# A change to a kernel

A Trainium2 kernel in raw Bass. Each change is traced through the code before it is run; then its result is given, and at the end why.

## The inputs

From the reference program:

~~~python
D_MODEL = 1024
BATCH = 1
SEQ = 512
DEPTH = 2
N_MIXERS = 4
D_FF = 2816
NORM_EPS = 1e-6
N_SUBLAYERS = 3
N_ADA = 3 * N_SUBLAYERS
POOL_WINDOWS = (2, 4, 8, 16)
POOL_GROUP = D_MODEL // len(POOL_WINDOWS)
POOL_MAX_W = max(POOL_WINDOWS)
FOX_HEADS = 16
FOX_HEAD_DIM = D_MODEL // FOX_HEADS
FOX_BLOCK = 128
S5_GROUP = 16
S5_GROUPS = D_MODEL // S5_GROUP
S5_STATE = 64
S5_DT_MIN = 1e-3
S5_DT_MAX = 1e-1
CONV_WIDTH = 3
LAYERS_PER_MIXER = tuple(len(range(m, DEPTH, N_MIXERS)) for m in range(N_MIXERS))
HEAD_DIM = 64
A_HEADS = 8
B_HEADS = 4
DILATED_CONFIGS = ((128, 1), (512, 4), (2048, 16))
MAX_WINDOW = 2048
Q_BLOCK = 128
A_WIDTH = A_HEADS * HEAD_DIM
B_QK_WIDTH = B_HEADS * 2 * HEAD_DIM
B_V_WIDTH = B_HEADS * 2 * HEAD_DIM
ATTN_IN = 3 * A_WIDTH + 2 * B_QK_WIDTH + B_V_WIDTH
ATTN_OUT = A_WIDTH + B_V_WIDTH
ATTN_SPLITS = (A_WIDTH, 2 * A_WIDTH, 3 * A_WIDTH, 3 * A_WIDTH + B_QK_WIDTH, 3 * A_WIDTH + 2 * B_QK_WIDTH)
LRU_WIDTH = D_MODEL
LRU_BLOCKS = 8
def setup_inputs(seed=0):
    out = dict(first_inputs(seed))
    for name, value in second_inputs(seed + 1).items():
        if name != "x":
            out[name + "_2"] = value
    return out
def setup_inputs(seed=0):
    import zlib
    import numpy as np
    out = dict(_drawn_inputs(seed))
    spreads = {}
    factors = {'norm_g': 3.893,
     'pool_scale': 3.228,
     'fox_q_gain': 8.0,
     'fox_k_gain': 8.0,
     'attn_norm_2': 3.626,
     'a_q_norm_2': 32.708,
     'a_k_norm_2': 40.372,
     'b_q_norm_2': 7.292,
     'b_k_norm_2': 7.352,
     'b_sub_norm_2': 157.857,
     'b_lam_q1_2': 32.448,
     'b_lam_k1_2': 200.0,
     'rec_norm_2': 20.439,
     'rec_conv_b_2': 13.783,
     'rec_gate_a_b_2': 58.646,
     'rec_gate_x_b_2': 57.278,
     'ffn_norm_2': 18.45,
     'ffn_conv_b_2': 31.924}
    for name, (base, spread) in spreads.items():
        noise = np.random.default_rng([zlib.crc32(name.encode()), seed]).standard_normal(out[name].shape)
        drawn = base * np.exp(spread * noise) if base else spread * noise
        out[name] = __import__('jax').numpy.asarray(drawn.astype(out[name].dtype))
    for name, factor in factors.items():
        out[name] = (out[name] * factor).astype(out[name].dtype)
    return out
~~~

## The kernel

This version passes the check below. Parts that the changes do not touch are left out, as marked.

~~~python
from contextlib import ExitStack, nullcontext
import numpy as np
import concourse.bass as bass
from concourse import mybir
F32, F32R, BF16, I32 = mybir.dt.float32, mybir.dt.float32r, mybir.dt.bfloat16, mybir.dt.int32
ALU = mybir.AluOpType
ACT = mybir.ActivationFunctionType
S, D, KT = 512, 1024, 8
DFF, FFN2 = 2816, 3072
NSUB = 6
ADA = 3 * D
EPS = 1e-6
RING = 4
HEADS, HD = 16, 64
# ... lines 15 to 20 left out
KT_AT = (0, 4, 7, 9)
T_PLAIN = ((4, True), (5, False), (6, False), (7, True), (4, False))
T_COMBINED = ((4, True), (5, True), (6, False))
COMBINED = 4
# ... lines 25 to 40 left out
def make_plan(upto=None):
# ... lines 42 to 62 left out
    for kind, f in seq:
        st = dict(f, kind=kind, **at)
        plan.append(st)
        add = dict(c=0, g=0, n=0, x=0, e=0, cv=0, q=0, a=0, o=0)
        if kind == "start":
            add.update(g=2, x=6)
        elif kind == "norm":
            add.update(g=1, n=1)
# ... lines 71 to 73 left out
                add["g"] += ng + 2
                add["e"] += ng
                add["x"] += 6
                if f["conv"] is not None:
                    add["cv"] += ng
# ... lines 79 to 85 stand in the diff
            add.update(c=8, g=2, x=6)
        elif kind == "rec":
            add.update(c=8 + 2 + 8, g=2 + 4 + 2, o=KT)
        elif kind == "finish":
            add.update(g=2)
        for k, v in add.items():
            at[k] += v
    for st, after in zip(plan, plan[1:] + [None]):
# ... lines 94 to 97 left out
def build(nc, A, out, upto=None):
    plan, NCH = make_plan(upto)
    ctx = ExitStack()
    with ctx:
        def sb(name, shape, dt=F32, at=None):
            return (at or ctx).enter_context(nc.sbuf_tensor(name, shape, dt))
        def sem(name):
            return ctx.enter_context(nc.semaphore(name))
        raw = sb("raw", [128, RING, 1024])
        wh = sb("wh", [128, RING, 1024], F32R)
        wl = sb("wl", [128, RING, 1024], F32R)
        X = sb("X", [128, KT, S])
        HH = sb("HH", [128, KT, S], F32R)
        HL = sb("HL", [128, KT, S], F32R)
        with ExitStack() as hidden:
# ... lines 113 to 118 stand in the diff
            WK = sb("WK", [128, 4, S], F32, temps)
            SG = sb("SG", [128, 2, S], F32, temps)
            PR = sb("PR", [128, 2, S], F32, temps)
            HT = sb("HT", [128, 2, S], F32, temps)
            bands = sb("bands", [128, 1280], F32, temps)
        PTS = sb("PTS", [128, 20, 128])
        TBa = sb("TBa", [128, 2, 1280])
        TBb = sb("TBb", [128, 1280])
        par = sb("par", [128, NCOL])
        ident = sb("ident", [128, 128])
        identb = sb("identb", [128, 128], BF16)
        maskb = sb("maskb", [128, 128], BF16)
# ... lines 131 to 136 stand in the diff
        lam = sb("lam", [128, 8])
        gains = sb("gains", [128, 8])
        NM = sb("NM", [128, 4, 4])
        Z = sb("Z", [128, 4, 4])
        rz = sb("rz", [128, 4, 4])
        SZ = sb("SZ", [128, 2, 4])
        QB = arena[:, 0:4096].rearrange("p (k t) -> p k t", k=KT)
        KB = arena[:, 4096:8192].rearrange("p (k t) -> p k t", k=KT)
        VB = arena[:, 8192:12288].rearrange("p (k c) -> p k c", k=4)
# ... lines 146 to 148 left out
        ada_tiles = [acc[:, 1, 1024:2048], acc[:, 1, 2048:3072], piece[:, 0:1024]]
        accf = acc[:, :, :].rearrange("p a c -> p (a c)")
        SP_ = accf[:, 0:5120].rearrange("p (s c) -> p s c", s=4)
        OT = accf[:, 5120:6144].rearrange("p (s q w) -> p s q w", s=2, q=4)
# ... lines 153 to 155 left out
        ZT = arena[:, 0:4096].rearrange("p (a c) -> p a c", a=4)
# ... lines 157 to 171 left out
        PS = [ctx.enter_context(nc.psum_tensor(f"PS{i}", [128, 4, 512], F32)) for i in range(2)]
# ... lines 173 to 182 left out
        raw_full = [sem(f"raw_full{r}") for r in range(RING)]
        ada0_in = [sem(f"ada0_in{i}") for i in range(8)]
        ada_in = [sem(f"ada_in{i}") for i in range(ADA_RING)]
        bias_in = [sem(f"bias_in{i}") for i in range(4)]
        hi_done, lo_done, chunk_used, bank_free = (sem(n) for n in (
            "hi_done", "lo_done", "chunk_used", "bank_free"))
        par_in, x_in, bands_in, const_done = (sem(n) for n in (
            "par_in", "x_in", "bands_in", "const_done"))
        cond_done, ada0_step, ada_step = (sem(n) for n in ("cond_done", "ada0_step", "ada_step"))
        xt_done, x_ready, sq_ready, sq_added, sq_used, mean_ready = (sem(n) for n in (
            "xt_done", "x_ready", "sq_ready", "sq_added", "sq_used", "mean_ready"))
        seed_ready, root_ready, rb_ready = (sem(n) for n in (
            "seed_ready", "root_ready", "rb_ready"))
        ht_done, hh_done, h_ready, vec_step, act_step = (sem(n) for n in (
            "ht_done", "hh_done", "h_ready", "vec_step", "act_step"))
        gate_act, act_hi, a_ready, conv_base, tap_done, prod = (sem(n) for n in (
# ... lines 199 to 204 stand in the diff
            "score_done", "s_ready", "p_ready", "tr_done", "pt_act", "pt_vec"))
        pv_done, pv_read, sub_normed, o_turned, o_hi, o_ready = (sem(n) for n in (
            "pv_done", "pv_read", "sub_normed", "o_turned", "o_hi", "o_ready"))
        bias_masked, rz_ready, combined, sub_summed, o_copied = (sem(n) for n in (
            "bias_masked", "rz_ready", "combined", "sub_summed", "o_copied"))
        lam_dot, lam_exp, sp_neg, sp_exp = (sem(n) for n in (
            "lam_dot", "lam_exp", "sp_neg", "sp_exp"))
        mixed, mixed_all, pooled = (sem(n) for n in ("mixed", "mixed_all", "pooled"))
        rc_base, rc_tap, rc_conv, rc_hi, rc_ready = (sem(n) for n in (
            "rc_base", "rc_tap", "rc_conv", "rc_hi", "rc_ready"))
        gate_used, gates_done, tanh_done, exp_done, t_read, root_done = (sem(n) for n in (
            "gate_used", "gates_done", "tanh_done", "exp_done", "t_read", "root_done"))
        ix_done, y_done, gelu_ready, y_prod, y_hi = (sem(n) for n in (
            "ix_done", "y_done", "gelu_ready", "y_prod", "y_hi"))
        out_rows, out_vec, out_act, out_done = (sem(n) for n in (
            "out_rows", "out_vec", "out_act", "out_done"))
        def P(name, i=0, n=1):
            c = COL[name] + i
            return par[:, c:c + n]
# ... lines 224 to 231 left out
        def _(sp):
# ... lines 233 to 235 left out
            sp.dma_start(bones[:, :], A["bones"]).then_inc(par_in, 16)
            sp.dma_start(condb, A["params"][0:1, NCOL + NBAND:].broadcast_to((128, D))).then_inc(par_in, 16)
# ... lines 238 to 249 left out
            if rounds > 1:
                with sp.Fori(1, rounds) as i:
                    for r in range(RING):
                        sp.wait_ge(lo_done, i * RING + (r + 1 - RING))
                        load(i * RING + r, r)
            for c in range(max(rounds, 1) * RING, NCH):
                sp.wait_ge(lo_done, c + 1 - RING)
# ... lines 257 to 260 left out
            for a in range(4):
                sp.wait_ge(out_vec if a % 2 else out_act, a // 2 + 1)
                sp.dma_start(rows[:, a, 512:D], XOUT[:, a, 512:D]).then_inc(out_done, 16)
            sp.wait_ge(out_done, 80)
        @block.gpsimd
        def _(pl):
            pl.memset(ones[:, :], 1.0).then_inc(const_done, 1)
# ... lines 268 to 272 left out
            for st in plan:
                if st["kind"] == "attend":
                    if st["fox"]:
                        pl.wait_ge(cum_done, 1)
                        pl.dma_start(negcum, HT[0:HEADS, 0, :]).then_inc(cum_out, 16)
                        pl.wait_ge(cum_out, 16)
                    for i in range(PAIRS):
# ... lines 280 to 284 left out
                        for u in range(2):
                            h, slot = 2 * i + u, 2 * (pair % 2) + u
                            if st["fox"]:
                                for qt in range(4):
                                    w = 128 * (qt + 1)
                                    pl.dma_start(TB[slot][:, SEG[qt]:SEG[qt + 1]],
                                                 negcum[h:h + 1, 0:w].broadcast_to((128, w))).then_inc(bias_in[slot], 16)
# ... lines 292 to 312 left out
        def _(act):
            at = dict(split=0)
            F = nc.scalar.activation
            def split(c, dc=0):
                r = c % RING
                act.wait_ge(raw_full[r], dc * 4 + 16 * (c // RING + 1))
                if c >= RING:
                    act.wait_ge(chunk_used, dc + (c + 1 - RING))
                F(wh[:, r, :], raw[:, r, :], ACT.Copy).then_inc(hi_done, 1)
            def split_until(n):
                while at["split"] < min(n, NCH):
                    split(at["split"])
                    at["split"] += 1
            def split_loop(n, dc):
                for c in range(at["split"], at["split"] + n):
                    split(c, dc)
            act.wait_ge(par_in, 80)
# ... lines 330 to 335 stand in the diff
            F(lam[:, 2:4], lam[:, 0:2], ACT.Exp).then_inc(lam_exp, 1)
            def square(nm, k):
                n = nm["n"]
                if k % 4 < 3:
                    act.wait_ge(x_ready, nm["x"] - 6 + (k // 4) * 3 + k % 4 + 1)
                else:
                    act.wait_ge(bank_free, nm["g"] - 1 + k // 4)
# ... lines 343 to 345 left out
                F(WK[:, slot, :], X[:, k, :], ACT.Square).then_inc(sq_ready, 1)
# ... lines 347 to 371 left out
            def hidden_group(st, e, g, c_end, cv, j, dt, it):
                act.wait_ge(chunk_used, c_end + it * 8)
                if st["conv"] is None:
                    F(SG[:, :, :], PS[g % 2][:, 0:2, :], ACT.Silu).then_inc(gate_act, 1)
                else:
                    for t in range(4):
# ... lines 378 to 383 left out
                        F(WK[:, t, :], PS[g % 2][:, t, :], ACT.Identity, bias=b, scale=w2).then_inc(conv_base, 1)
                    act.wait_ge(bank_free, g + 1 + it * 2)
                    F(SG[:, :, :], WK[:, 0:2, :], ACT.Gelu_apprx_tanh).then_inc(gate_act, 1)
                if st["conv"] is None:
                    act.wait_ge(bank_free, g + 1 + it * 2)
# ... lines 389 to 391 left out
                F(dst, PR[:, :, :], ACT.Copy).then_inc(act_hi, 1)
            for st in plan:
                kind, c, g = st["kind"], st["c"], st["g"]
                if kind == "norm":
                    n = st["n"]
                    act.wait_ge(mean_ready, n + 1)
                    F(st4[:, 1, :], st4[:, 0, :], ACT.Abs_reciprocal_sqrt).then_inc(seed_ready, 1)
                    split_until(c + RING)
                    for i in range(KT):
# ... lines 401 to 403 left out
                        else:
                            act.wait_ge(bank_free, g + 1)
# ... lines 406 to 408 left out
                        else:
                            F(HH[:, k, :], HT[:, k % 2, :], ACT.Copy).then_inc(hh_done, 1)
# ... lines 411 to 435 left out
                elif kind == "poolmix":
                    for part in range(2):
                        act.wait_ge(chunk_used, c + part + 1)
                        F(ZT[:, 0:2, 512 * part:512 * part + 512], PS[(g + part) % 2][:, 0:2, :], ACT.Copy).then_inc(mixed, 1)
                        split_until(c + part + 1 + RING)
                    for k in range(KT):
                        square(st["next"], k)
                elif kind == "project":
# ... lines 444 to 457 stand in the diff
                        q = st["q"] + i
                        for t in range(4):
                            F(dst[:, t, :], PS[g % 2][:, t, :], ACT.Copy).then_inc(act_step, 1)
# ... lines 461 to 466 stand in the diff
                            else:
                                act.wait_ge(bank_free, g + 1)
                            F(PR[:, :, :], SG[:, :, :], ACT.Abs_reciprocal_sqrt).then_inc(qk_root, 1)
                            split_until(c_end + RING + 2 + p)
                            if p == 0 or i == 3:
                                act.wait_ge(qk_done, 2 * q + p + 1)
                        c, g = c_end, g + 1
# ... lines 474 to 476 left out
                    act.wait_ge(chunk_used, c + 8)
                    F(VB[:, 2:4, 512:1024], PS[(g + 1) % 2][:, 2:4, :], ACT.Copy).then_inc(v_half, 1)
                    split_until(c + 8 + RING)
                elif kind == "attend":
                    p0, fox = st["a"] // 2, st["fox"]
                    for i in range(PAIRS + (2 if fox else 3)):
                        if 1 <= i < PAIRS:
                            pair_exp(p0 + i, i, (0, 1))
                        if 2 <= i <= PAIRS + 1 and plain(fox, i - 2):
                            act.wait_ge(pv_done, p0 + i - 1)
                            F(OT_flat(p0 + i - 2), attend_bank(6, g), ACT.Copy).then_inc(o_copied, 1)
                        if 1 <= i <= PAIRS:
# ... lines 489 to 492 left out
                            for r, (bank, mine) in enumerate(t_rounds(fox, i - 1)):
                                n = min(4, 10 * (1 + plain(fox, i - 1)) - m)
                                if mine:
                                    act.wait_ge(tr_done, before(b, 5, 3) + r + 1)
                                    F(PTS[:, m:m + n, :], attend_bank(bank, g)[:, 0:128 * n], ACT.Copy).then_inc(pt_act, 1)
# ... lines 498 to 500 left out
                        if 2 <= i <= PAIRS + 1:
                            b = p0 + i - 2
                            act.wait_ge(pv_read, b + 1)
                            if plain(fox, i - 2):
                                F(HH[:, i - 2, :], OT_flat(b), ACT.Copy).then_inc(o_hi, 1)
# ... lines 506 to 513 left out
                elif kind == "rec":
# ... lines 515 to 519 left out
                    def rec_hi(t):
                        act.wait_ge(rc_conv, t + 1)
                        F(AH[:, t, :], WK[:, t % 4, :], ACT.Copy).then_inc(rc_hi, 1)
                    split_until(c + 4 + RING)
                    act.wait_ge(chunk_used, c + 4)
# ... lines 525 to 537 left out
                    for h in range(2):
                        cg, tiles = c0 + 8 + 5 * h, range(4 * h, 4 * h + 4)
# ... lines 540 to 560 left out
                        for t in tiles:
                            act.wait_ge(tanh_done, t + 1)
                            F(lru_r(t), lru_r(t), ACT.Exp, scale=sp4[:, 5, t:t + 1]).then_inc(exp_done, 1)
                        for t in tiles:
                            split_until(cg + 1 + RING + 1 + t % 4 // 2)
                            act.wait_ge(t_read, t + 1)
                            F(lru_t(t), lru_t(t), ACT.Sqrt).then_inc(root_done, 1)
                        split_until(cg + 5 + RING - 1)
                        act.wait_ge(chunk_used, cg + 5)
                        if h == 1:
                            for t in range(4):
                                act.wait_ge(y_done, t + 1)
                                act.wait_ge(y_prod, t + 1)
                                F(HH[:, t, :], gelu_at(0)[:, t, :], ACT.Copy).then_inc(y_hi, 1)
                        F(gelu_at(h), PS[g % 2][:, :, :], ACT.Gelu_apprx_tanh).then_inc(gelu_ready, 1)
                        act.wait_ge(gelu_ready, h + 1)
                        act.sem_inc(bank_free, 1)
                        split_until(cg + 5 + RING)
                        g += 1
                    for t in range(4, KT):
                        act.wait_ge(y_prod, t + 1)
                        F(HH[:, t, :], gelu_at(1)[:, t - 4, :], ACT.Copy).then_inc(y_hi, 1)
                elif kind == "finish":
                    for a in (0, 2):
                        act.wait_ge(xt_done, KT + 2 + a)
                        F(XOUT[:, a, 512:D], PS[(g + 1) % 2][:, a, :], ACT.Copy).then_inc(out_act, 1)
                elif kind == "start":
                    for k in range(KT):
                        act.wait_ge(xt_done, k + 1)
                        F(X[:, k, :], PS[k // 4][:, k % 4, :], ACT.Copy).then_inc(x_ready if k % 4 < 3 else bank_free, 1)
# ... lines 591 to 594 left out
        def _(dve):
            at = dict(split=0, step=0, ada=0)
            TT, TS, STT = nc.vector.tensor_tensor, nc.vector.tensor_scalar, nc.vector.scalar_tensor_tensor
            def link(ins):
                at["step"] += 1
                ins.then_inc(vec_step, 1)
                dve.wait_ge(vec_step, at["step"])
            def split(c, dc=0):
                r = c % RING
                dve.wait_ge(hi_done, dc + (c + 1))
                TT(wl[:, r, :], raw[:, r, :], wh[:, r, :].bitcast(F32), ALU.subtract).then_inc(lo_done, 1)
            def split_until(n):
                while at["split"] < min(n, NCH):
                    split(at["split"])
                    at["split"] += 1
            def rsqrt(y, v, t, last=None):
                link(TS(y.bitcast(I32), v.bitcast(I32), -0.5, RSQRT_SEED, ALU.mult, ALU.add))
                for i in range(3):
                    link(TT(t, v, y, ALU.mult))
                    link(STT(t, t, -0.5, y, ALU.mult, ALU.mult))
                    ins = STT(y, t, 1.5, y, ALU.add, ALU.mult)
# ... lines 616 to 619 left out
            def log1p_half(w, e, z, p):
                link(TS(z, e, 2.0, None, ALU.add))
                link(nc.vector.reciprocal(z, z))
                link(TT(w, e, z, ALU.mult))
                link(TT(z, w, w, ALU.mult))
                link(TS(p, z, LOG1P[-1], None, ALU.mult))
                for cc in LOG1P[-2::-1]:
# ... lines 627 to 633 stand in the diff
            TT(sp4[:, 0, :], sp4[:, 0, :], P("aparam", 0, KT), ALU.min).then_inc(sp_neg, 1)
            link(nc.vector.tensor_tensor_reduce(WK[:, 0, 0:64], P("lam", 0, 64), P("lam", 64, 64), 1.0, 0.0,
                                                ALU.mult, ALU.add, lam[:, 0:1]))
            nc.vector.tensor_tensor_reduce(WK[:, 0, 64:128], P("lam", 128, 64), P("lam", 192, 64), 1.0, 0.0,
                                           ALU.mult, ALU.add, lam[:, 1:2]).then_inc(lam_dot, 1)
            for i, (nm, f) in enumerate([("fq", 0.125), ("fk", 1.0), ("aq", 0.125), ("ak", 1.0), ("bq", 0.125),
                                         ("bk", 1.0), ("bsub", 1.0 - 0.2)]):
                TS(gains[:, i:i + 1], P(nm), f, None, ALU.mult)
            dve.wait_ge(sp_exp, 1)
            log1p_half(sp4[:, 2, :], sp4[:, 1, :], sp4[:, 3, :], sp4[:, 4, :])
            link(STT(sp4[:, 7, :], sp4[:, 2, :], 2.0, sp4[:, 6, :], ALU.mult, ALU.add))
            link(TS(sp4[:, 7, :], sp4[:, 7, :], 4.0, None, ALU.mult))
            link(TS(sp4[:, 5, :], sp4[:, 7, :], -2.0, None, ALU.mult))
            dve.wait_ge(lam_exp, 1)
            link(TT(lam[:, 4:5], lam[:, 3:4], lam[:, 2:3], ALU.subtract))
            link(TS(lam[:, 5:6], lam[:, 4:5], -0.2, None, ALU.add))
            def add_out(st, g, c_end, first, gate):
                dve.wait_ge(chunk_used, c_end)
                for t in range(4):
# ... lines 653 to 658 left out
                    ins.then_inc(x_ready if t < 3 else bank_free, 1)
# ... lines 660 to 681 left out
            def add_square(nm, k):
# ... lines 683 to 685 left out
                TT(WK[:, SUM_SLOT, :], WK[:, SUM_SLOT, :], WK[:, (k - 1) % 2, :], ALU.add).then_inc(sq_added, 1)
# ... lines 687 to 773 left out
            for st in plan:
# ... lines 775 to 856 left out
                elif kind == "poolmix":
                    gate, nm = mod[:, st["s"], 16:24], st["next"]
                    for part in range(2):
                        dve.wait_ge(chunk_used, c + part + 1)
# ... lines 861 to 863 left out
                        dve.sem_inc(bank_free, 1)
                        split_until(c + part + 1 + RING)
                    for k in range(KT):
                        dve.wait_ge(pooled, k + 1)
                        x = X[:, k, :]
                        STT(x, PS[(g + 2 + k // 4) % 2][:, k % 4, :], gate[:, k:k + 1], x, ALU.mult, ALU.add)\
                            .then_inc(x_ready if k % 4 < 3 else bank_free, 1)
                        if 1 <= k < KT - 1:
                            add_square(nm, k)
                elif kind == "project":
                    gate = None if st["gate"] is None else mod[:, st["gate"], 16:24]
                    split_until(c + 4 + RING)
# ... lines 876 to 903 stand in the diff
                                .then_inc(qk_var if p == 0 else bank_free, 1)
                            dve.wait_ge(qk_root, 2 * q + p + 1)
                            y, t = PR[:, :, :], WK[:, 2 * p:2 * p + 2, :]
                            link(TT(t, SG[:, :, :], y, ALU.mult))
                            link(STT(t, t, -0.5, y, ALU.mult, ALU.mult))
                            link(STT(t, t, 1.5, y, ALU.add, ALU.mult))
                            d = dst[:, 2 * p:2 * p + 2, :]
                            STT(d, d, gain, t, ALU.mult, ALU.mult).then_inc(qk_done, 1)
# ... lines 912 to 914 left out
                    dve.wait_ge(chunk_used, c + 4)
                    nc.vector.tensor_copy(VB[:, :, 0:512], PS[g % 2][:, :, :]).then_inc(bank_free, 1)
# ... lines 917 to 919 left out
                    dve.wait_ge(chunk_used, c + 8)
                    nc.vector.tensor_copy(VB[:, 0:2, 512:1024], PS[(g + 1) % 2][:, 0:2, :]).then_inc(v_half, 1)
                    dve.wait_ge(v_half, 2 if st["fox"] else 4)
                    dve.sem_inc(bank_free, 1)
                    split_until(c + 8 + RING)
                elif kind == "attend":
                    p0, fox = st["a"] // 2, st["fox"]
                    for i in range(PAIRS + (2 if fox else 3)):
# ... lines 928 to 939 left out
                        if 2 <= i <= PAIRS + 1:
                            b = p0 + i - 2
                            dve.wait_ge(pv_done, b + 1)
                            if plain(fox, i - 2):
                                o = OT_flat(b)
                                dve.wait_ge(o_copied, before(b + 1, 1, 0))
                                TT(o, o, attend_bank(7, g), ALU.mult).then_inc(pv_read, 1)
# ... lines 947 to 976 left out
                elif kind == "rec":
# ... lines 978 to 1013 left out
                    for h in range(2):
                        cg = c0 + 8 + 5 * h
                        split_until(cg + 1 + RING)
                        for t in range(4 * h, 4 * h + 5):
                            if t < 4 * h + 4:
# ... lines 1019 to 1022 left out
                                STT(lru_a(t), lru_r(t), 1.0, lru_t(t), ALU.add, ALU.mult).then_inc(t_read, 1)
# ... lines 1024 to 1039 left out
                        for t in range(4):
# ... lines 1041 to 1043 left out
                            TT(gel, lru_i(4 * h + t), gel, ALU.mult).then_inc(y_prod, 1)
# ... lines 1045 to 1047 left out
                elif kind == "finish":
                    for a in (1, 3):
                        dve.wait_ge(xt_done, KT + 2 + a)
                        nc.vector.tensor_copy(XOUT[:, a, 512:D], PS[(g + 1) % 2][:, a, :]).then_inc(out_vec, 1)
        @block.tensor
        def _(pe):
            MM = nc.tensor.matmul
            def unit(c, half, g, operands, first, last, dc=0, swap=False, lo_after=None, signal=None):
                r = c % RING
                if half == 0:
                    pe.wait_ge(lo_done, dc + (c + 1))
                def weights(part, j):
                    return part[:, r, 512 * half + 128 * j:512 * half + 128 * j + 128]
                if lo_after:
                    for j in range(4):
                        MM(PS[g % 2][:, j, :], weights(wh, j), operands(j)[0], start=first, stop=False)
                        MM(PS[g % 2][:, j, :], weights(wl, j), operands(j)[0], start=False, stop=False)
                    pe.wait_ge(*lo_after)
                    for j in range(4):
                        mm = MM(PS[g % 2][:, j, :], weights(wh, j), operands(j)[1], start=False, stop=last)
                else:
                    for j in range(4):
                        xh, xl = operands(j)
                        if swap:
                            w = slice(512 * half, 512 * half + 512)
                            trio = ((xh, wh[:, r, w]), (xh, wl[:, r, w]), (xl, wh[:, r, w]))
                        else:
                            trio = ((weights(wh, j), xh), (weights(wh, j), xl), (weights(wl, j), xh))
                        for i, (l, x) in enumerate(trio):
                            mm = MM(PS[g % 2][:, j, :], l, x, start=(first and i == 0), stop=(last and i == 2))
                if half == 1:
# ... lines 1079 to 1085 stand in the diff
                    lo_after = None
                    for s_, v in (ready(k) if ready else ()):
                        if k == 0 and s_ is h_ready and not swap:
                            lo_after = (s_, v)
# ... lines 1090 to 1096 stand in the diff
                for _ in range(n):
                    MM(PS[g % 2][:, 3, :], identb[:, :], maskb[:, :].unsqueeze(1).broadcast_to((128, 4, 128)),
                       start=True, stop=True, skip_group_check=True)
            def square_sums(nm, slot):
                if slot == SUM_SLOT:
# ... lines 1102 to 1104 left out
                for a in range(4):
                    mm = MM(PS[nm["g"] % 2][:, 0, a:a + 1], WK[:, slot, 128 * a:128 * a + 128], ones[:, 0:1],
                            start=(slot == SUM_SLOT and a == 0), stop=(slot == LAST_SLOT), skip_group_check=True)
                if slot == LAST_SLOT:
                    mm.then_inc(sq_used, 1)
            def turn_back(g, half):
                pe.wait_ge(bank_free, g - 1 + half)
                for a in range(4):
                    for k in range(4):
                        mm = nc.tensor.transpose(PS[(g + half) % 2][:, a, 128 * k:128 * k + 128],
                                                 X[:, 4 * half + k, 128 * a:128 * a + 128], ident[:, :])
                    if half or a == 3:
                        mm.then_inc(xt_done, 1)
            def tilewise(st, c, g, nt, operand, ready=None):
                nm = st["next"]
                pe.wait_ge(bank_free, g - 1)
                for b in range(4 * nt):
                    j, k, r = b // nt, b % nt, (c + b // 8) % RING
                    if b % 8 == 0:
                        pe.wait_ge(lo_done, c + b // 8 + 1)
                    if nm and b == (2 * nt if nt > 2 else 4 * nt - 1):
                        pe.wait_ge(bank_free, nm["g"] - 1)
# ... lines 1127 to 1130 left out
                    if ready and k == 0:
                        pe.wait_ge(*ready(j))
                    xh, xl = operand(j, k)
                    w = slice(128 * (b % 8), 128 * (b % 8) + 128)
                    for i, (l, x) in enumerate(((wh[:, r, w], xh), (wh[:, r, w], xl), (wl[:, r, w], xh))):
                        mm = MM(PS[g % 2][:, j, :], l, x, start=(k == 0 and i == 0), stop=(k == nt - 1 and i == 2))
                    if b % 8 == 7:
                        mm.then_inc(chunk_used, 1)
                if nm and nt == 2:
                    square_sums(nm, SUM_SLOT)
            def score_mms(pair, i, g, rounds):
                for rnd, qts in enumerate(ROUNDS):
                    for qt in qts if rnd in rounds else ():
                        w, o = 128 * (qt + 1), (128 if qt == 2 else 0)
                        for u in range(2):
                            rows = slice(64 * u, 64 * u + 64)
                            mm = MM(attend_bank(u + 2 * (rnd == 1), g)[:, o:o + w], QB[rows, i, 128 * qt:128 * qt + 128],
                                    KB[rows, i, 0:w], start=True, stop=True, skip_group_check=True)
                            if qt == qts[-1]:
                                mm.then_inc(score_done, 1)
            def value_mms(pair, i, fox, g):
# ... lines 1152 to 1154 left out
                if plain(fox, i):
# ... lines 1156 to 1162 left out
                    for qt in range(4):
                        for u in range(2):
                            mm = MM(attend_bank(7, g)[64 * u:64 * u + 64, 128 * qt:128 * qt + 128],
                                    rz[:, slot + u, qt:qt + 1].broadcast_to((128, 64)), ident[:, :],
                                    start=True, stop=True, skip_group_check=True)
                else:
                    col = 512 + 128 * (i - COMBINED)
                    for qt in range(4):
                        for kt in range(qt + 1):
                            mm = MM(bank[:, 128 * qt:128 * qt + 128], PTS[:, KT_AT[kt] + qt - kt, :], VB[:, kt, col:col + 128],
                                    start=(kt == 0), stop=(kt == qt), skip_group_check=True)
                mm.then_inc(pv_done, 1)
            def transposes(pair, i, fox, g):
# ... lines 1176 to 1181 left out
                for r, (bank, _) in enumerate(t_rounds(fox, i)):
# ... lines 1183 to 1186 left out
                    for m, (u, kt, qt) in enumerate(blocks[4 * r:4 * r + 4]):
                        mm = nc.tensor.transpose(attend_bank(bank, g)[:, 128 * m:128 * m + 128],
                                                 SP_[:, 2 * (pair % 2) + u, SEG[qt] + 128 * kt:SEG[qt] + 128 * kt + 128],
                                                 ident[:, :])
                    mm.then_inc(tr_done, 1)
            def turn_pair(st, k):
                pe.wait_ge(sub_normed, k - COMBINED + 1)
                pe.wait_ge(s_ready, 4 * st["a"] + 8 * PAIRS)
                for qt in range(4):
                    mm = nc.tensor.transpose(attend_bank(k - COMBINED, st["g"])[:, 128 * qt:128 * qt + 128],
                                             OT[:, (st["a"] // 2 + k) % 2, qt, :], ident[:, :])
                mm.then_inc(o_turned, 1)
            def h_tile(k, j):
                return HH[:, k, :], HL[:, k, :]
# ... lines 1201 to 1207 stand in the diff
                if kind == "start":
                    pe.wait_ge(x_in, 16)
                    for k in range(KT):
                        for a in range(4):
                            mm = nc.tensor.transpose(PS[k // 4][:, k % 4, 128 * a:128 * a + 128],
                                                     XIN[:, a, 128 * k:128 * k + 128], ident[:, :])
                        mm.then_inc(xt_done, 1)
                elif kind == "norm":
                    ps, s = PS[g % 2], st["s"]
                    if s == 0:
                        pe.wait_ge(bank_free, g)
# ... lines 1219 to 1223 left out
                    for a in range(4):
                        mm = MM(ps[:, 2, 128 * a:128 * a + 128], st4[:, 1, a:a + 1].broadcast_to((128, 128)), ident[:, :],
                                start=True, stop=True)
                    mm.then_inc(rb_ready, 1)
                    keep_busy(g, 5)
                elif kind == "ffn":
                    e = st["e"]
                    c_last = c + sum(4 * ng + nt for ng, nt in st["halves"])
                    for ng, nt in st["halves"]:
                        pairs = ng // 2
                        with pe.Fori(0, pairs) as it:
                            for u in range(2):
                                group(c + 4 * u, g + u, KT, h_tile, h_ready_at if u == 0 else None,
                                      dc=it * 8, dg=it * 2)
# ... lines 1238 to 1248 left out
                elif kind == "poolmix":
                    nm = st["next"]
                    for part in range(2):
                        pe.wait_ge(bank_free, g + part - 1)
                        pe.wait_ge(lo_done, c + part + 1)
                        r, ps = (c + part) % RING, PS[(g + part) % 2]
                        for kk in range(4):
                            k, w = 4 * part + kk, slice(256 * kk, 256 * kk + 256)
                            pe.wait_ge(h_ready, 8 * n - 8 + k + 1)
                            for a in range(4):
                                o, t = ps[:, a, 256 * (kk // 2):256 * (kk // 2) + 256], slice(128 * a, 128 * a + 128)
                                for i, (l, x) in enumerate(((HH[:, k, t], wh[:, r, w]), (HH[:, k, t], wl[:, r, w]),
                                                            (HL[:, k, t], wh[:, r, w]))):
                                    mm = MM(o, l, x, start=(kk == 0 and i == 0), stop=(kk == 3 and i == 2),
                                            skip_group_check=True)
                        mm.then_inc(chunk_used, 1)
                    pe.wait_ge(bands_in, 16)
                    for d in range(KT):
# ... lines 1267 to 1269 left out
                        if d == 7:
                            pe.wait_ge(bank_free, nm["g"] - 1)
                        for b in range(4):
                            n_, o = (BAND if b < 3 else 128), (d // 2 * 2 + (b > 0)) * BAND
                            mm = MM(PS[(g + 2 + half) % 2][:, j, 128 * b:128 * b + n_], ZT[:, b, 128 * d:128 * d + 128],
                                    bands[:, o:o + n_], start=(b == 0), stop=(b == 3), skip_group_check=True)
# ... lines 1276 to 1306 stand in the diff
                                    pe.wait_ge(bank_free, g)
                                    pe.wait_ge(qk_done, 2 * q + 8)
                                    score_mms(pair, 0, g + 1, (0, 1))
                                def last_scores(g=g, pair=st["a"] // 2):
                                    pe.wait_ge(s_ready, 8 * pair + 4)
                                    score_mms(pair, 0, g + 1, (2,))
                                inserts = {2: first_scores, 6: last_scores}
# ... lines 1314 to 1320 stand in the diff
                    for i in range(PAIRS + 2):
                        if 1 <= i < PAIRS:
                            pe.wait_ge(s_ready, 8 * (p0 + i))
                            score_mms(p0 + i, i, g, (0, 1))
                        if i >= 2:
# ... lines 1326 to 1333 left out
                elif kind == "project":
                    if st["src"] == "attend":
# ... lines 1336 to 1338 left out
                        def ready(k):
# ... lines 1340 to 1342 left out
                    else:
                        def ready(k):
# ... lines 1345 to 1348 left out
                elif kind == "rec":
# ... lines 1350 to 1352 left out
                    for h in range(2):
                        for i in range(2):
                            pe.wait_ge(bank_free, g - 1)
# ... lines 1356 to 1363 left out
def _pack(inp):
    f = {k: np.asarray(v) for k, v in inp.items()}
    units = []
    def rows(w, k):
        return w[128 * k:128 * k + 128]
    def dense(w, cols):
        for c in cols:
            for k in range(w.shape[0] // 128):
                units.append(rows(w, k)[:, c:c + 512])
# ... lines 1373 to 1380 left out
    def ffn(w_in, w_out, halves):
        width, g0, k0 = w_in.shape[1] // 2, 0, 0
        for ng, nt in halves:
# ... lines 1384 to 1389 left out
            dense(part, (0,))
            if k0:
                tilewise(part, 512)
            else:
                dense(part, (512,))
            g0, k0 = g0 + ng, k0 + nt
    h1, h2 = [(6, 12), (5, 10)], [(6, 12), (6, 12)]
    wi, wo, fx = f["ffn_w_in"], f["ffn_w_out"], f["fox_w_in"][0]
    ffn(wi[0, 0], wo[0, 0], h1)
    pw = f["pool_w"][0]
    for w in pw:
        units.append(np.concatenate([rows(w, 0), rows(w, 1)], 1))
    ffn(wi[0, 1], wo[0, 1], h1)
# ... lines 1403 to 1410 stand in the diff
    project(f["attn_w_out_2"][0])
    ffn(f["ffn_w_up_2"][0], f["ffn_w_down_2"][0], h2)
    dense(f["rec_w_in_2"][0], (1024,))
    tilewise(f["rec_w_in_2"][0], 1536)
    ga, gx = f["rec_gate_a_w_2"][0], f["rec_gate_x_w_2"][0]
    for half in range(2):
        for i in (2 * half, 2 * half + 1):
            units.append(np.concatenate([ga[2 * i], gx[2 * i], ga[2 * i + 1], gx[2 * i + 1]], 1))
        dense(f["rec_w_in_2"][0], (512 * half,))
    project(f["rec_w_out_2"][0])
    ffn(f["ffn_w_up_2"][1], f["ffn_w_down_2"][1], h2)
    n = len(units) // 2
    stream = np.empty((n + NSUB * NADA, 128, 1024), np.float32)
    stream[n:] = f["ada_w"].transpose(0, 2, 1).reshape(NSUB * NADA, 128, 1024)
    for i, u in enumerate(units):
# ... lines 1426 to 1464 left out
def _tables():
    ident = np.eye(128, dtype=np.float32)
    mask = np.where(np.arange(128)[:, None] >= np.arange(128)[None], 0, MASKED).astype(np.float32)
    bones = np.kron(np.eye(2), np.ones((64, 64))).astype(np.float32)
# ... lines 1469 to 1479 left out
def kernel(**inputs):
# ... lines 1481 to 1483 left out
    ident, mask, bones, alibi = _tables()
# ... lines 1485 to 1493 left out
~~~

## The check

Each version is built for the chip and then run in the instruction-level simulator with its race detector on. The run must end, and the outputs must be finite and agree with the reference within bounds. A version can fail by a data race, a semaphore race, a deadlock, NaN or inf, wrong values, a read of memory that it has not written, or a refusal by the build. The simulator fills memory that was never written with NaN and refuses most reads of bytes that still belong to an earlier tile.

## Change 1, to the kernel above

~~~diff
--- before.py
+++ after.py
@@ -79,7 +79,7 @@
         elif kind == "poolmix":
             add.update(c=2, g=4, x=6)
         elif kind == "attproj":
-            add.update(c=24 + f["fox"], g=6 + f["fox"], q=4)
+            add.update(c=24 + f["fox"], g=6, q=4)
         elif kind == "attend":
             add.update(g=1, a=HEADS, o=KT - 1)
         elif kind == "project":
@@ -113,6 +113,9 @@
             AH = sb("AH", [128, 12, S], F32R, hidden)
             AL = sb("AL", [128, 12, S], F32R, hidden)
         arena = sb("arena", [128, 12 * 1024])
+        with ExitStack() as squares:
+            SH = sb("SH", [128, 4, S], F32R, squares)
+            SL = sb("SL", [128, 4, S], F32R, squares)
         acc = sb("acc", [128, 2, ADA])
         piece = sb("piece", [128, 1536])
         with ExitStack() as temps:
@@ -131,6 +134,7 @@
         maskf = sb("maskf", [128, 128])
         ones = sb("ones", [128, 128])
         bones = sb("bones", [128, 128])
+        bonesr = sb("bonesr", [128, 128], F32R)
         mod = sb("mod", [128, NSUB, 24])
         st4 = sb("st4", [128, 6, 4])
         sp4 = sb("sp4", [128, 8, KT])
@@ -199,6 +203,7 @@
             "gate_act", "act_hi", "a_ready", "conv_base", "tap_done", "prod"))
         qk_square, qk_stat, qk_var, qk_root, qk_done, v_half = (sem(n) for n in (
             "qk_square", "qk_stat", "qk_var", "qk_root", "qk_done", "v_half"))
+        qk_hi, qk_lo, f_read = (sem(n) for n in ("qk_hi", "qk_lo", "f_read"))
         f_neg, f_exp, cum_done, cum_out = (sem(n) for n in (
             "f_neg", "f_exp", "cum_done", "cum_out"))
         score_done, s_ready, p_ready, tr_done, pt_act, pt_vec = (sem(n) for n in (
@@ -330,6 +335,7 @@
             F(condb, condb, ACT.Silu).then_inc(cond_done, 1)
             F(identb[:, :], ident[:, :], ACT.Copy).then_inc(const_done, 1)
             F(maskb[:, :], maskf[:, :], ACT.Copy).then_inc(const_done, 1)
+            F(bonesr[:, :], bones[:, :], ACT.Copy).then_inc(const_done, 1)
             act.wait_ge(sp_neg, 1)
             F(sp4[:, 1, :], sp4[:, 0, :], ACT.Exp).then_inc(sp_exp, 1)
             act.wait_ge(lam_dot, 1)
@@ -444,14 +450,16 @@
                     split_until(c + 4 + RING)
                     tilewise_tail(st, c + 4, 8)
                 elif kind == "attproj":
-                    if st["fox"]:
-                        split_until(c + 1 + RING)
-                        act.wait_ge(f_neg, 1)
-                        F(WK[0:HEADS, 1, :], WK[0:HEADS, 0, :], ACT.Exp).then_inc(f_exp, 1)
-                        act.wait_ge(cum_done, 1)
-                        c, g = c + 1, g + 1
+                    def square_hi(idx, t):
+                        act.wait_ge(qk_square, idx + 1)
+                        F(SH[:, t, :], WK[:, t, :], ACT.Copy).then_inc(qk_hi, 1)
                     for i in range(4):
                         c_end = c + 4
+                        if st["fox"] and i == 0:
+                            split_until(c + 4 + RING)
+                            act.wait_ge(f_neg, 1)
+                            F(piece[0:HEADS, 512:1024], piece[0:HEADS, 0:512], ACT.Exp).then_inc(f_exp, 1)
+                            c_end = c + 5
                         split_until(c_end + RING)
                         act.wait_ge(chunk_used, c_end)
                         dst = qk_dst(st["fox"], i)
@@ -461,6 +469,9 @@
                             if t == 0 and i > 0:
                                 act.wait_ge(qk_done, 2 * q)
                             F(WK[:, t, :], PS[g % 2][:, t, :], ACT.Square).then_inc(qk_square, 1)
+                            if t:
+                                square_hi(4 * q + t - 1, t - 1)
+                        square_hi(4 * q + 3, 3)
                         for p in range(2):
                             if p == 0:
                                 act.wait_ge(qk_var, q + 1)
@@ -627,7 +638,7 @@
                     link(STT(p, p, cc, z, ALU.add, ALU.mult))
                 link(STT(w, p, 1.0, w, ALU.add, ALU.mult))
             dve.wait_ge(par_in, 80)
-            dve.wait_ge(const_done, 3)
+            dve.wait_ge(const_done, 4)
             dve.sem_inc(a_ready, 1)
             link(TS(sp4[:, 0, :], P("aparam", 0, KT), -1.0, None, ALU.mult))
             link(TS(sp4[:, 6, :], sp4[:, 0, :], 0.0, None, ALU.max))
@@ -876,28 +887,32 @@
                     add_out(st, g, c + 4, 0, gate)
                     tilewise_tail(st, c + 4, g + 1, 8, gate)
                 elif kind == "attproj":
-                    if st["fox"]:
-                        split_until(c + 1 + RING)
-                        dve.wait_ge(chunk_used, c + 1)
-                        z, e_, w, m = (WK[0:HEADS, i, :] for i in (0, 1, 2, 3))
-                        p, zz, mn = SG[0:HEADS, 0, :], SG[0:HEADS, 1, :], PR[0:HEADS, 0, :]
-                        TS(mn, PS[g % 2][0:HEADS, 0, :], P("bf")[0:HEADS, :], None, ALU.add).then_inc(bank_free, 1)
-                        dve.wait_ge(bank_free, g + 1)
-                        link(TS(w, mn, -1.0, None, ALU.mult))
-                        TT(z, w, mn, ALU.min).then_inc(f_neg, 1)
-                        link(TS(m, mn, 0.0, None, ALU.min))
-                        dve.wait_ge(f_exp, 1)
-                        log1p_half(w, e_, zz, p)
-                        link(STT(p, w, -2.0, m, ALU.mult, ALU.add))
-                        nc.vector.tensor_tensor_scan(HT[0:HEADS, 0, :], ones[0:HEADS, 0:1].broadcast_to((HEADS, S)), p,
-                                                     0.0, ALU.mult, ALU.subtract).then_inc(cum_done, 1)
-                        c, g = c + 1, g + 1
                     for i in range(4):
                         c += 4
+                        if st["fox"] and i == 0:
+                            split_until(c + RING - 1)
+                            dve.wait_ge(chunk_used, c)
+                            z, e_, w = (piece[0:HEADS, 512 * k:512 * k + 512] for k in range(3))
+                            m, p, zz, mn = accf[0:HEADS, 5120:5632], SG[0:HEADS, 0, :], SG[0:HEADS, 1, :], PR[0:HEADS, 0, :]
+                            TS(mn, PS[(g + 1) % 2][0:HEADS, 0, :], P("bf")[0:HEADS, :], None, ALU.add).then_inc(f_read, 1)
+                            dve.wait_ge(f_read, 1)
+                            link(TS(w, mn, -1.0, None, ALU.mult))
+                            TT(z, w, mn, ALU.min).then_inc(f_neg, 1)
+                            link(TS(m, mn, 0.0, None, ALU.min))
+                            c += 1
+                            split_until(c + RING - 1)
+                            dve.wait_ge(f_exp, 1)
+                            log1p_half(w, e_, zz, p)
+                            link(STT(p, w, -2.0, m, ALU.mult, ALU.add))
+                            nc.vector.tensor_tensor_scan(HT[0:HEADS, 0, :], ones[0:HEADS, 0:1].broadcast_to((HEADS, S)), p,
+                                                         0.0, ALU.mult, ALU.subtract).then_inc(cum_done, 1)
                         split_until(c + RING)
                         q = st["q"] + i
                         dst = qk_dst(st["fox"], i)
                         gain = gains[:, attn_scales(st["fox"])[i]:attn_scales(st["fox"])[i] + 1]
+                        for t in range(4):
+                            dve.wait_ge(qk_hi, 4 * q + t + 1)
+                            TT(SL[:, t, :], WK[:, t, :], SH[:, t, :].bitcast(F32), ALU.subtract).then_inc(qk_lo, 1)
                         for p in range(2):
                             dve.wait_ge(qk_stat, 4 * q + 2 * p + 2)
                             TS(SG[:, :, :], PS[g % 2][:, 2 * p:2 * p + 2, :], 1.0 / HD, EPS, ALU.mult, ALU.add)\
@@ -1079,7 +1094,7 @@
                     mm.then_inc(chunk_used, 1)
                 elif signal:
                     mm.then_inc(signal, 1)
-            def group(c, g, n, tiles, ready=None, inserts=None, dc=0, dg=0, swap=False):
+            def group(c, g, n, tiles, ready=None, inserts=None, dc=0, dg=0, swap=False, skip_after=KT):
                 if g >= 2:
                     pe.wait_ge(bank_free, dg + (g - 1))
                 for k in range(n):
@@ -1090,7 +1105,7 @@
                             pe.wait_ge(hh_done, v)
                         else:
                             pe.wait_ge(s_, v)
-                    unit(c + k // 2, k % 2, g, lambda j: tiles(k, j), k == 0, k == n - 1, dc, swap, lo_after)
+                    unit(c + k // 2 + (k > skip_after), k % 2, g, lambda j: tiles(k, j), k == 0, k == n - 1, dc, swap, lo_after)
                     if inserts and k in inserts:
                         inserts[k]()
             def keep_busy(g, n):
@@ -1201,7 +1216,7 @@
             def a_tile(k, j):
                 return AH[:, k, :], AL[:, k, :]
             pe.wait_ge(par_in, 80)
-            pe.wait_ge(const_done, 3)
+            pe.wait_ge(const_done, 4)
             for st in plan:
                 kind, c, g, n = st["kind"], st["c"], st["g"], st["n"]
                 h_ready_at = lambda k: [(h_ready, 8 * n - 8 + k + 1)]
@@ -1276,31 +1291,35 @@
                         mm.then_inc(pooled, 1)
                     square_sums(nm, SUM_SLOT)
                 elif kind == "attproj":
-                    q, pend = st["q"], []
-                    def stat(gq, t, idx):
+                    q = st["q"]
+                    def stat(gq, ts, idx):
                         def go():
-                            pe.wait_ge(qk_square, idx + 1)
-                            MM(PS[gq % 2][:, t, :], bones[:, :], WK[:, t, :], start=True, stop=True).then_inc(qk_stat, 1)
+                            for t in ts:
+                                pe.wait_ge(qk_lo, idx + t + 1)
+                                MM(PS[gq % 2][:, t, :], bonesr[:, :], SH[:, t, :], start=True, stop=False)
+                                MM(PS[gq % 2][:, t, :], bonesr[:, :], SL[:, t, :], start=False, stop=True).then_inc(qk_stat, 1)
                         return go
-                    if st["fox"]:
-                        pe.wait_ge(bank_free, g - 1)
+                    def forget(c=c, g=g):
+                        pe.wait_ge(bank_free, g)
+                        pe.wait_ge(h_ready, 8 * n)
+                        pe.wait_ge(lo_done, c + 4)
+                        r = (c + 3) % RING
                         for k in range(KT):
-                            pe.wait_ge(h_ready, 8 * n - 8 + k + 1)
-                            if k == 0:
-                                pe.wait_ge(lo_done, c + 1)
                             w = slice(128 * k, 128 * k + 128)
-                            r = c % RING
                             for i, (l, x) in enumerate(((wh[:, r, w], HH[:, k, :]), (wh[:, r, w], HL[:, k, :]),
                                                         (wl[:, r, w], HH[:, k, :]))):
-                                mm = MM(PS[g % 2][:, 0, :], l, x, start=(k == 0 and i == 0), stop=(k == KT - 1 and i == 2))
+                                mm = MM(PS[(g + 1) % 2][:, 0, :], l, x, start=(k == 0 and i == 0), stop=(k == KT - 1 and i == 2))
                         mm.then_inc(chunk_used, 1)
-                        c, g = c + 1, g + 1
                     inserts = None
                     for i in range(6):
-                        ready = h_ready_at if i == 0 and not st["fox"] else None
+                        ready = h_ready_at if i == 0 else None
+                        with_forget = st["fox"] and i == 0
+                        if st["fox"] and i == 1:
+                            pe.wait_ge(f_read, 1)
                         if i < 4:
-                            group(c, g, KT, h_tile, ready, inserts)
-                            inserts = {2 + t: stat(g, t, 4 * (q + i) + t) for t in range(4)}
+                            group(c, g, KT, h_tile, ready, {5: forget} if with_forget else inserts,
+                                  skip_after=5 if with_forget else KT)
+                            inserts = {2: stat(g, (0, 1), 4 * (q + i)), 3: stat(g, (2, 3), 4 * (q + i))}
                         else:
                             if i == 5:
                                 def first_scores(g=g, q=st["q"], pair=st["a"] // 2):
@@ -1314,7 +1333,7 @@
                             group(c, g, KT, lambda k, j: (HH[:, k, 128 * j:128 * j + 128], HL[:, k, 128 * j:128 * j + 128]),
                                   None, inserts, swap=True)
                             inserts = None
-                        c, g = c + 4, g + 1
+                        c, g = c + 4 + with_forget, g + 1
                 elif kind == "attend":
                     p0, fox = st["a"] // 2, st["fox"]
                     pe.wait_ge(bank_free, g)
@@ -1403,8 +1422,9 @@
     ffn(wi[1, 0], wo[1, 0], h1)
     forget = np.zeros((128, KT, 128), np.float32)
     forget[:, :, :HEADS] = fx[:, 3 * D:].reshape(KT, 128, HEADS).transpose(1, 0, 2)
-    units += [forget.reshape(128, 1024)[:, :512], forget.reshape(128, 1024)[:, 512:]]
-    dense(fx, range(0, 3 * D, 512))
+    dense(fx, (0,))
+    units[-2:-2] = [forget.reshape(128, 1024)[:, :512], forget.reshape(128, 1024)[:, 512:]]
+    dense(fx, range(512, 3 * D, 512))
     project(f["fox_w_o"][0])
     ffn(wi[1, 1], wo[1, 1], h1)
     dense(f["attn_w_in_2"][0], (0, 512, 1536, 2048, 1024, 2560))
~~~

### Trace

1. Hunks in order.
- Plan: `attproj` takes g=6 always; c stays 24 + fox.
- SH and SL (F32R, 8 KiB each per partition) are allocated after `arena` and released before `acc`.
- New `bonesr` (F32R, 512 B); new semaphores `qk_hi`, `qk_lo`, `f_read`.
- ACT: a third `const_done` copy, `square_hi`, and the forget Exp moved to `piece[0:16, 512:1024]`.
- DVE: the forget chain moves inside i=0, with z, e_, w in `piece` and m in `accf[5120:5632]`; SL subtractions are added.
- PE: `group` gains `skip_after`; `stat` becomes two matmuls per t; `forget` is an insert after k=5 into `PS[(g+1)%2][:,0]`.
- Pack: the two forget units move before the last two units of the first dense block.

2. Weight order. `dense(fx, (0,))` appends 8 units. `units[-2:-2] = [...]` gives u0..u5, f0, f1, u6, u7. With c as first chunk: c..c+2 hold u0..u5, c+3 the forget weights, c+4 u6 and u7. PE uses `c + k // 2 + (k > skip_after)` with skip_after=5: k=4,5 give c+2; k=6,7 give c+4. `forget` uses `r = (c + 3) % RING`. The sum is 5+4·5=25, equal to 24+fox. The packing agrees.

3. `chunk_used` order. k=1,3,5 raise it to c+1, c+2, c+3. The insert runs after unit k=5, so `forget` raises it to c+4 and k=7 to c+5. ACT may overwrite slot (c+3)%4 with chunk c+7 at `chunk_used` ≥ c+4, which is after forget. Slot c+4 is rewritten by chunk c+8 at c+5. No weight is overwritten early.

4. Can i=0 deadlock? ACT has `split_until(c + 4 + RING)`: its last chunk c+7 needs `chunk_used` c+4, which is forget. Forget needs `lo_done` c+4, `h_ready` 8n and `bank_free` g.
- DVE first runs `split_until(c + RING - 1)` with c already advanced by 4: seven chunks from the start. The last has index c+6 and needs ACT's copy after `chunk_used` c+3. PE reaches that with `lo_done` c+3, which comes earlier in DVE's own sequence.
- DVE then waits for c+4, reads the bank and signals `f_neg`; ACT takes Exp. DVE's next split needs `hi_done` c+8, done by ACT before its `f_neg` wait. Then `f_exp` follows. PE k=6 needs only `lo_done` c+5.
- The later `split_until(c_end + RING)` needs `chunk_used` c+5 from k=7. No cycle.

5. PSUM for forget. Is `PS[(g+1)%2]` free? It belonged to group g-1, the norm. `pe.wait_ge(bank_free, g)` is the wait that group g+1 would use itself. Group g accumulates in `PS[g%2]`, so forget's start flag touches another bank. DVE reads the result, then raises `f_read`; PE waits `f_read` ≥ 1 before group i=1 writes that bank. `bank_free` no longer gets the forget increment, and the plan's g drops by the same one. ACT and DVE both lost their `g + 1`. The counts agree.

6. The forget chain's scratch. ACT reads z only after `f_neg`. `f_exp` then implies z has been computed, so `log1p_half` may overwrite w. m is linked before its read, and so is p before the scan. `PR` holds mn; ACT writes PR only after `qk_var`, which DVE signals after the scan. HT row 0 is written after `chunk_used` c+4, whose matmuls waited for every `h_ready`; the norm's reads of HT are over. GpSimd's fox DMAs start after `cum_done`, which follows all reads of piece and m.

7. Earlier users of that memory. Could adaptive-modulation loads still target `piece` or accf 5120 on? `ada_tiles` names `acc[:, 1, 1024:3072]` and `piece[:, 0:1024]`. The lines that schedule them are left out. What is printed: SP_ and OT take all of acc in the fox attention right after, with first scores in this same attproj. That does not settle the earlier groups; the question stays open as a risk.

8. SH and SL alias acc: 16 KiB against 24 KiB, so accf 0:4096 if placement follows the release order, like AH/AL and arena. This misses m at 5120. SP_ does overlap. First scores wait `qk_done` 2q+8; those follow `qk_stat` for all sixteen t, which follow the last matmul reads of SH and SL. SP_ data derived from the scores comes later still.

9. Square path, by hand, with q the global index. At t=1 ACT squares WK[1], then `square_hi(4q, 0)` waits `qk_square` ≥ 4q+1. The final call waits 4q+4. DVE waits `qk_hi` ≥ 4q+t+1 and writes SL; PE waits `qk_lo` ≥ 4(q_st+i)+t+1. These are the same counts.
- Reuse at i≥1: ACT waits `qk_done` 2q at t=0 before touching WK or SH, and this implies the previous `qk_stat` waits. DVE rewrites SL after its own `qk_stat` 4q+4 wait of the previous i.
- DVE overwrites WK[0:2] as scratch only after `qk_root`, past all four `qk_hi`.
- PE overwrites PSUM bank t only after ACT squared it and the residual is done.

10. Stat inserts. For i=1 they run after k=2 and k=3. ACT's split at p=0 reaches chunk c_end+5 and needs `chunk_used` c_end+2. That is raised in unit k=3, and the k=2 insert needs only `qk_lo`, produced before DVE's p loop. At p=1 it needs c_end+3, from k=5, with weights already split. The i=3 stats run in group i=4. No cycle, and no insert is lost.

11. Operands. bonesr, SH and SL are F32R outputs of ACT Copy or DVE subtract, like wh and wl. The moving size is 512 and each output is one bank. bones is loaded under `par_in` 80, which ACT awaits. `const_done` is memset plus three copies = 4, and both visible waits were raised to 4. SH+SL reproduces the fp32 square, so precision is close to the earlier one.

12. Space in bytes: raw/wh/wl 49152, X/HH/HL 49152, arena 49152, acc 24576, piece 6144, PTS/TBa/TBb 25600: 203776. Constants with bonesr 3072, small tiles about 1216: 208064. The limit is about 212992 (the Trainium skill, SBUF page: about 208 KiB usable after scratch). `par` may take about 4900 B, 1232 columns; NCOL is left out, so the total cannot be closed. The growth itself is only 512 B.

13. Weighing. No printed line yields a failure. The riskiest new access is forget's write into the other PSUM half, closed by `pe.wait_ge(bank_free, g)` before and `pe.wait_ge(f_read, 1)` after. Residual risks are the unseen users of acc and piece, and the space margin. The forecast is that the version passes.

Verdict before the run: it passes the check (chance of passing: 78 in 100).

### Result

The version failed with a data race.

~~~text
RaceCondition: Single-core race (core 0)
READ(wh) without proper synchronization with prior op WRITE(wh) which is Activation instruction #73, but this READ is only synchronized with Activation instructions through #72.
Prior Instruction I-791 : ACT Activation wait:S[chunk_used]>=26 out=[dt.float32r@wh_set+1024:[[4096, 128], [1, 1024]]] in=[dt.float32@raw_set+1024:[[4096, 128], [1, 1024]], 0, 1, 0] func=ActivationFunctionType.Copy  update:S[hi_done]++1
Current Instruction I-8682 :  PE Matmult wait:S[a_ready]>=6 out=[dt.float32@PS1_set:[[2048, 128], [1, 512]]] in=[dt.float32r@AH_set+4608:[[6144, 128], [1, 512]], dt.float32r@wh_set+1536:[[4096, 128], [1, 128]]] start_tensor_calc=False stop_tensor_calc=False tile_size=(128, 128) tile_position=(0, 0) 
~~~

## Trying a fix

The prior write is ACT's copy into `wh` slot 1. Its wait `chunk_used>=26` is `c + 1 - RING`, so c=29. The current PE read takes `AH_set+4608`, tile k=9, and `wh_set+1536`, which is slot 1 plus 512, so half 1. `h1` starts with 6 groups of 4 chunks, so its output group likely starts at chunk 24 with n=12. Tile 9 belongs in chunk 28, slot 0. The change's default `skip_after=KT` makes `k > skip_after` true from k=9, giving 24+4+1=29. `unit` waits on `lo_done` only when half is 0, so tile 8 waited for chunk 28 and nothing covers chunk 29. Tiles 10 and 11 are shifted too. The repair must shift only in the group holding the forget chunk. An absent skip should be `None`, both as the default and at the attproj call, whatever n is.

~~~diff
--- before.py
+++ after.py
@@ -1095,5 +1095,5 @@
                 elif signal:
                     mm.then_inc(signal, 1)
-            def group(c, g, n, tiles, ready=None, inserts=None, dc=0, dg=0, swap=False, skip_after=KT):
+            def group(c, g, n, tiles, ready=None, inserts=None, dc=0, dg=0, swap=False, skip_after=None):
                 if g >= 2:
                     pe.wait_ge(bank_free, dg + (g - 1))
@@ -1106,5 +1106,6 @@
                         else:
                             pe.wait_ge(s_, v)
-                    unit(c + k // 2 + (k > skip_after), k % 2, g, lambda j: tiles(k, j), k == 0, k == n - 1, dc, swap, lo_after)
+                    skipped = int(skip_after is not None and k > skip_after)
+                    unit(c + k // 2 + skipped, k % 2, g, lambda j: tiles(k, j), k == 0, k == n - 1, dc, swap, lo_after)
                     if inserts and k in inserts:
                         inserts[k]()
@@ -1319,5 +1320,5 @@
                         if i < 4:
                             group(c, g, KT, h_tile, ready, {5: forget} if with_forget else inserts,
-                                  skip_after=5 if with_forget else KT)
+                                  skip_after=5 if with_forget else None)
                             inserts = {2: stat(g, (0, 1), 4 * (q + i)), 3: stat(g, (2, 3), 4 * (q + i))}
                         else:
~~~

Groups of 10 or 12 tiles again read chunk `c + k // 2`, as the passing kernel did, and the fox group still steps over its forget chunk at k=6 and 7. No count or space total changes. The run stopped in the first feed-forward, so the whole new attproj path is untested. Left-out users of `acc` and `piece` could still race with SH, SL or the forget scratch. The printed waits balance, so passing is more likely than not. Chance of passing: 77 in 100.

The patched version passed the check.

The run confirms the cause: with the inert default the race is gone, and the attproj path, untested until then, passes too. The patched version was not run on a chip. The patch cures the fault and gives up nothing of the change. The start at chunk 24 rests on left-out lines, as the try's "likely" says. The `None` at the attproj call alters nothing, since k ends at 7 there; the default decides.

## Why change 1 failed

The rule comes from the code and the message: a read of a ring slot must follow a wait that covers the write of the chunk it reads, at that chunk's own count or a later one. Before change 1 `unit` was called with `c + k // 2` and no added term, so each odd tile read the chunk whose `lo_done` wait the even tile before it had made. A chip would be harmed too: the tile is multiplied by another tile's weights even when the copy has landed.

The trace in hindsight. Step 2 is true for the call that it treats, but it stopped short. It worked out `(k > skip_after)` only for the attproj call with 5 and closed with "The packing agrees". That other callers keep k ≤ 8 was assumed and never checked. No step worked out the added term for the calls that take the default.

The printed code showed the danger: `AH` has 12 tiles, `a_tile` indexes them by k, `h1, h2 = [(6, 12), (5, 10)], [(6, 12), (6, 12)]`, `group` takes a free `n`, and `c_last` adds `nt` chunks per half.

Step 13's "No printed line yields a failure" is therefore false. Its residual risks, the users of `acc` and `piece` and the space margin, were not the fault: the version was built, and the patched version keeps that layout and passes.

To carry over. When a shared helper gains a parameter whose default should be inert, evaluate the new expression over the whole index range of every caller, including those the diff does not touch. Where only the first half of a chunk waits, check that the second half still reads that chunk or one the waits cover.
